# A change to a kernel

A Trainium2 kernel in Tile for eight cores. Each change is traced through the code before it is run; then its result is given, and at the end why.

## The inputs

From the reference program:

~~~python
D_MODEL = 1024
BATCH = 1
SEQ = 512
DEPTH = 1
HEAD_DIM = 64
A_HEADS = 4
A_VDIM = 2 * HEAD_DIM
B_HEADS = 8
B_KV_HEADS = 2
B_GROUP = B_HEADS // B_KV_HEADS
A_OUT = A_HEADS * A_VDIM
B_OUT = B_HEADS * HEAD_DIM
D_MIX = A_OUT + B_OUT
A_QK = A_HEADS * 2 * HEAD_DIM
B_Q = B_HEADS * HEAD_DIM
B_KV = B_KV_HEADS * HEAD_DIM
SPLITS = (A_QK, A_QK, A_OUT, B_Q, B_KV, B_KV)
D_IN_PROJ = sum(SPLITS)
Q_BLOCK = 128
GRID_W = 64
ROPE_THETA = 10000.0
EPS = 1e-6
N_EXPERTS = 32
TOP_K = 4
D_EXPERT = 1024
SWIGLU_LIMIT = 7.0
SWIGLU_ALPHA = 1.702
MOE_BLOCK = 256
kernel_name = "hymba_diffattn_axialgqa_moe_encoder"
_drawn_inputs = setup_float32
def setup_float32(seed: int = 0) -> dict:
    key = jax.random.key(0)
    ks = jax.random.split(key, 24)
    f = jnp.float32
    def nrm(k, shape, scale):
        return jax.random.normal(k, shape, f) * scale
    def gain(k, shape):
        return 1.0 + 0.02 * jax.random.normal(k, shape, f)
    L = DEPTH
    return {
        "x": jax.random.normal(ks[0], (BATCH, SEQ, D_MODEL), f),
        "norm1_g": gain(ks[1], (L, D_MODEL)),
        "w_in": nrm(ks[2], (L, D_MODEL, D_IN_PROJ), D_MODEL ** -0.5),
        "a_qnorm_g": gain(ks[3], (L, HEAD_DIM)),
        "a_knorm_g": gain(ks[4], (L, HEAD_DIM)),
        "a_lq1": nrm(ks[5], (L, HEAD_DIM), 0.1),
        "a_lk1": nrm(ks[6], (L, HEAD_DIM), 0.1),
        "a_lq2": nrm(ks[7], (L, HEAD_DIM), 0.1),
        "a_lk2": nrm(ks[8], (L, HEAD_DIM), 0.1),
        "a_subln_g": gain(ks[9], (L, A_VDIM)),
        "b_qnorm_g": gain(ks[10], (L, HEAD_DIM)),
        "b_knorm_g": gain(ks[11], (L, HEAD_DIM)),
        "w_out": nrm(ks[12], (L, D_MIX, D_MODEL), D_MIX ** -0.5),
        "norm2_g": gain(ks[13], (L, D_MODEL)),
        "router_w": nrm(ks[14], (L, D_MODEL, N_EXPERTS), D_MODEL ** -0.5),
        "router_b": nrm(ks[15], (L, N_EXPERTS), 0.01),
        "w_gate": nrm(ks[16], (L, N_EXPERTS, D_MODEL, D_EXPERT), D_MODEL ** -0.5),
        "b_gate": nrm(ks[17], (L, N_EXPERTS, D_EXPERT), 0.01),
        "w_up": nrm(ks[18], (L, N_EXPERTS, D_MODEL, D_EXPERT), D_MODEL ** -0.5),
        "b_up": nrm(ks[19], (L, N_EXPERTS, D_EXPERT), 0.01),
        "w_down": nrm(ks[20], (L, N_EXPERTS, D_EXPERT, D_MODEL), D_EXPERT ** -0.5),
        "b_down": nrm(ks[21], (L, N_EXPERTS, D_MODEL), 0.01),
    }
def setup_float32(seed=0):
    import zlib
    import numpy as np
    out = dict(_drawn_inputs(seed))
    spreads = {}
    factors = {'a_lq1': 98.944,
     'b_qnorm_g': 8.0,
     'b_knorm_g': 6.511,
     'b_gate': 8.0,
     'b_up': 23.065,
     'b_down': 8.0,
     'a_knorm_g': 3.071,
     'router_b': 2.729}
    for name, (base, spread) in spreads.items():
        noise = np.random.default_rng([zlib.crc32(name.encode()), seed]).standard_normal(out[name].shape)
        drawn = base * np.exp(spread * noise) if base else spread * noise
        out[name] = __import__('jax').numpy.asarray(drawn.astype(out[name].dtype))
    for name, factor in factors.items():
        out[name] = (out[name] * factor).astype(out[name].dtype)
    return out
def setup_inputs():
    return {k: jnp.asarray(v).astype(jnp.bfloat16) for k, v in setup_float32(0).items()}
~~~

## The kernel

This version passes the check below. Parts that the changes do not touch are left out, as marked.

~~~python
import math
import numpy as np
import concourse.bass as bass
import concourse.tile as tile
from concourse import mybir
F32 = mybir.dt.float32
I32 = mybir.dt.int32
F16 = mybir.dt.float16
BF16 = mybir.dt.bfloat16
ALU = mybir.AluOpType
ACTF = mybir.ActivationFunctionType
AX = mybir.AxisListType
E = mybir.EngineType
GROUPS = [list(range(8))]
CAP = 112
NW = 16
EPS = 1e-6
DEPTH = 4
def input_shard_spec():
    ax = ("core_a", "core_b", "hbm")
    return {
        "w_gate": (None, ax, None, None),
        "w_up": (None, ax, None, None),
        "w_down": (None, ax, None, None),
        "b_gate": (None, ax, None),
        "b_up": (None, ax, None),
    }
def _tables():
    p = np.arange(128)
    ident = np.eye(128, dtype=np.float32)
    upper = ((p[:, None] < 64) & (p[:, None] < (p[None, :] % 64))).astype(np.float32)
    ones = np.ones((128, 128), np.float32)
    iota = np.broadcast_to(np.arange(1, CAP + 1, dtype=np.float32), (128, CAP))
    c16 = np.concatenate([ident, upper, ones, iota], axis=1).astype(np.float16)
    fold = ((p[:, None] % 64) == (p[None, :] % 64)).astype(np.float32)
    pos = (4 * p[:, None] + np.arange(4)[None, :]).astype(np.float32)
    f1 = (10000.0 ** (-(np.arange(0, 64, 2, dtype=np.float32) / 64))).astype(np.float32)
    f2 = (10000.0 ** (-(np.arange(0, 32, 2, dtype=np.float32) / 32))).astype(np.float32)
    a1 = pos[:, :, None] * f1
    row, col = np.floor(pos / 64), pos % 64
    a2 = np.concatenate([row[:, :, None] * f2, col[:, :, None] * f2], -1)
    ang = np.stack([a1, a2], 2).astype(np.float32)
    c32 = np.concatenate([ident, fold], axis=1).astype(np.float32)
    rope = np.stack([np.cos(ang), np.sin(ang)], 1).reshape(128, 2 * 4 * 2 * 32)
    return c16, c32, rope.astype(np.float32)
def kernel(tc, ins, outs):
    nc = tc.nc
    V, A, T, G, SP = nc.vector, nc.scalar, nc.tensor, nc.gpsimd, nc.sync
# ... lines 49 to 55 left out
    with (
        tc.sbuf_pool(name="w", bufs=NW) as wp,
        tc.sbuf_pool(name="const", bufs=1) as cp,
        tc.manual_schedule(engines={E.PE, E.Activation, E.DVE, E.SP, E.Pool}),
    ):
        pp_cm = tc.psum_pool(name="ps", bufs=8)
        psum = {"pool": pp_cm.__enter__()}
        def bank(dt=F32, n=None):
            n = n or (512 if dt == F32 else 1024)
            return psum["pool"].tile([128, n], dt, tag="bank", name="bank")
        c16 = cp.tile([128, 384 + CAP], F16, name="c16")
        id16, upper, ones16 = c16[:, 0:128], c16[:, 128:256], c16[:, 256:384]
        iota1 = c16[:, 384 : 384 + CAP]
        c32 = cp.tile([128, 256], F32, name="c32")
        id32, fold = c32[:, 0:128], c32[:, 128:256]
        rowp = cp.tile([74, 128], BF16, name="rowp")
        colp = cp.tile([128, 74], F32, name="colp")
        rw = cp.tile([128, 8, 32], BF16, name="rw")
        rw32 = cp.tile([128, 8, 32], F32, name="rw32")
        rb = cp.tile([128, 32], BF16, name="rb")
        g2 = cp.tile([128, 512], BF16, name="g2")
        xr = cp.tile([128, 512], BF16, name="xr")
        bd = cp.tile([32, 1024], BF16, name="bd")
        lq = cp.tile([64, 4, 64], BF16, name="lq")
        wz = cp.tile([128, 512], F16, name="wz")
        G.memset(wz[:], 0.0)
        id16b = cp.tile([128, 128], BF16, name="id16b")
        xb = cp.tile([128, 512], F32, name="xb")
        g_all = cp.tile([128, 8, 32], F16, name="g_all")
        h2_all = cp.tile([128, 8, 512], F16, name="h2_all")
        order = []
        for what, e in (("gu", 0), ("gu", 1), ("d", 0), ("gu", 2), ("d", 1), ("gu", 3), ("d", 2), ("d", 3)):
            for b in range(2):
                if what == "gu":
                    order += [(n, e, b, (slice(2 * p, 2 * p + 2), slice(0, 512))) for n in ("w_gate", "w_up") for p in range(4)]
                else:
                    for c in range(2):
                        order += [("w_down", e, b, (slice(4 * p, 4 * p + 4), slice(256 * c, 256 * c + 256))) for p in range(2)]
        chunk = {}
        issued = []
        def after(d, i):
            tc.add_manual_dep(
                d.ins, i.ins.name, mybir.DependencyInfo(mybir.DependencyClass.Sync, mybir.DependencyReason.DATA), reason="pace",
            )
        def stream(n, gate=None):
            for _ in range(min(n, len(order) - len(issued))):
                name, e, half, (ks, ns) = order[len(issued)]
                if (name, e, half) not in chunk:
                    chunk[name, e, half] = wp.tile([128, 8, 512], BF16, tag="w", name="wchunk")
                t = chunk[name, e, half]
                src = ins[name][0, e].rearrange("(k p) n -> p k n", p=128)[:, :, half * 512 : half * 512 + 512]
                d = SP.dma_start(out=t[:, ks, ns], in_=src[:, ks, ns])
                if len(issued) >= DEPTH:
                    after(d, issued[-DEPTH])
                if gate is not None:
                    after(d, gate)
                    gate = None
                issued.append(d)
        tick = cp.tile([1, 8], F32, name="tick")
        def sent(i):
            return G.memset(tick[:, i : i + 1], 0.0)
        def warm(n):
            w = bank()
            for _ in range(n):
                T.matmul(w[:], lhsT=id16, rhs=wz[:], start=True, stop=True)
        A.preload_act_table_set("natural_log_exp_and_others")
        if True:
            ap_cm = tc.sbuf_pool(name="attn", bufs=1)
            ap_ = ap_cm.__enter__()
            x_sb = wp.tile([128, 4, 1024], BF16, tag="w", name="x_sb")
            w_sb = wp.tile([128, 8, 448], BF16, tag="w", name="w_sb")
            wout = [wp.tile([128, 8, 512], BF16, tag="w", name="wout") for _ in range(2)]
            rope = ap_.tile([128, 2, 4, 2, 32], F32, name="rope")
            gain = ap_.tile([128, 4, 64], BF16, name="gain")
            g1row = ap_.tile([8, 128], BF16, name="g1row")
# ... lines 131 to 172 left out
            gq = ap_.tile([128, 4, 64], F32, name="gq")
            gs_ = ap_.tile([128, 4, 64], F32, name="gs_")
            T1 = ap_.tile([128, 2, 4, 2, 64], F32, name="T1")
            T2 = ap_.tile([128, 2, 4, 2, 64], F32, name="T2")
# ... lines 177 to 189 left out
            w16 = ap_.tile([128, 8, 448], F16, name="w16")
            g1big = ap_.tile([128, 8, 128], BF16, name="g1big")
            qkT = ap_.tile([128, 2, 512], F16, name="qkT")
            va = ap_.tile([128, 4, 192], F16, name="va")
            xT = ap_.tile([128, 8, 512], BF16, name="xT")
            junk = ap_.tile([128, 1024], BF16, name="junk")
            ss1 = ap_.tile([128, 4], F32, name="ss1")
            rx = ap_.tile([128, 4], F32, name="rx")
            epsb = ap_.tile([128, 4], F32, name="epsb")
# ... lines 199 to 219 left out
            A.activation(rx[:], rx[:], ACTF.Exp, scale=-0.5)
            def qk_proj(i):
                ws = slice(128 * i, 128 * i + 128)
                pq = bank()
                for t in range(4):
                    for k in range(8):
                        T.matmul(pq[:, t * 128 : t * 128 + 128], lhsT=xT[:, k, t * 128 : t * 128 + 128], rhs=w16[:, k, ws], start=k == 0, stop=k == 7)
                qk[i] = pq
            def v_proj(t0):
                pv = bank()
                for t in (t0, t0 + 1):
                    for k in range(8):
                        T.matmul(pv[:, (t - t0) * 192 : (t - t0) * 192 + 192], lhsT=xT[:, k, t * 128 : t * 128 + 128], rhs=w16[:, k, 256:448], start=k == 0, stop=k == 7)
                return pv
            def v_out(t0, pv):
                for t in (t0, t0 + 1):
                    A.activation(va[:, t, :], pv[:, (t - t0) * 192 : (t - t0) * 192 + 192], ACTF.Copy, scale=rx[:, t : t + 1])
            def rotate(i):
                pq = qk[i]
                sq = rp.tile([128, 512], F32, name="sq")
                A.activation(sq[:], pq[:], ACTF.Square)
                a = rp.tile([128, 512], F32, name="ra")
                b = rp.tile([128, 512], F32, name="rb_")
# ... lines 243 to 249 left out
                s = rp.tile([128, 8], F32, name="s8")
                V.reduce_sum(out=s[:], in_=sq[:].rearrange("p (v f) -> p v f", v=8), axis=AX.X)
                V.scalar_tensor_tensor(
                    out=s[:].rearrange("p (t v) -> p t v", v=2), in0=s[:].rearrange("p (t v) -> p t v", v=2), scalar=1.0 / 64,
                    in1=epsb[:].unsqueeze(2).to_broadcast([128, 4, 2]), op0=ALU.mult, op1=ALU.add,
                )
                A.activation(s[:], s[:], ACTF.Ln)
                A.activation(s[:], s[:], ACTF.Exp, scale=-0.5)
                ra[i], s8[i] = a, s
            def finish_qk(i):
                qk16 = rp.tile([128, 4, 128], F16, name="qk16")
                V.tensor_tensor(
                    out=qk16[:].rearrange("p t (v f) -> p (t v) f", v=2),
                    in0=ra[i][:].rearrange("p (v f) -> p v f", v=8),
                    in1=s8[i][:].unsqueeze(2).to_broadcast([128, 8, 64]),
                    op=ALU.mult,
                )
                pt = bank(F16)
                for t in range(4):
                    T.transpose(pt[:, t * 128 : t * 128 + 128], qk16[:, t, :], id16)
                A.copy(qkT[:, i, :], pt[:, 0:512])
            qk_proj(0)
            qk_proj(1)
            pv0 = v_proj(0)
            warm(10)
            rotate(0)
            rotate(1)
# ... lines 277 to 280 left out
            finish_qk(1)
            warm(4)
            rp_cm.__exit__(None, None, None)
            o_send = cp.tile([128, 4, 192], F16, name="o_send")
            o_recv = cp.tile([64, 8, 192], F16, name="o_recv")
            cc_cm = tc.collective(replica_groups=GROUPS, shared_outs=[o_recv[:], h2_all[:], g_all[:]], sems=3)
            cc = cc_cm.__enter__()
            def send(cc, i, dst, src, **pattern):
                inc = cc.remote_dma_broadcast_einops(dst, src, remote_sem=cc.sems[i], **pattern)
                cc.wait_inc(cc.sems[i], inc, acquire=[dst])
            units = [(t, br) for t in range(4) for br in range(2)]
            with tc.sbuf_pool(name="sm", bufs=4) as sp_:
                Ps, dens, PTs = {}, {}, {}
                for i in range(len(units) + 3):
                    if i < 8:
                        t, br = units[i]
                        b0 = br * 64
                        s_ps = bank()
                        T.matmul(s_ps[:], lhsT=qkT[b0 : b0 + 64, 1, t * 128 : t * 128 + 128], rhs=qkT[b0 : b0 + 64, 0, :], start=True, stop=True)
                        nm = sp_.tile([128, 1], F32, name="nm")
                        V.tensor_reduce(out=nm[:], in_=s_ps[:], axis=AX.X, op=ALU.max, negate=True)
                        P = sp_.tile([128, 512], F16, name="P")
                        den = sp_.tile([128, 1], F32, name="den")
                        A.activation(P[:], s_ps[:], ACTF.Exp, bias=nm[:], accum_out=den[:])
                        Ps[i], dens[i] = P, den
                    if 0 <= i - 2 < 8:
                        j = i - 2
                        pt = bank(F16)
                        for kt in range(4):
                            T.transpose(pt[:, kt * 128 : kt * 128 + 128], Ps[j][:, kt * 128 : kt * 128 + 128], id16)
                        PT = sp_.tile([128, 512], F16, name="PT")
                        V.tensor_copy(out=PT[:], in_=pt[:, 0:512])
                        V.reciprocal(out=dens[j][:], in_=dens[j][:])
                        PTs[j] = PT
                    if 0 <= i - 3 < 8:
                        j = i - 3
                        t, br = units[j]
                        c0, cn = (0, 128) if br == 0 else (128, 64)
                        o_ps = bank()
                        for kt in range(4):
# ... lines 321 to 324 left out
            ap_cm.__exit__(None, None, None)
            bp_cm = tc.sbuf_pool(name="rows", bufs=1, reuse_waits="tile")
            ap_ = bp_cm.__enter__()
            pcol = bank(BF16)
# ... lines 329 to 332 left out
            lp = cp.tile([64, 2, 64], F32, name="lp")
            ls = cp.tile([64, 2], F32, name="ls")
            neglam = cp.tile([64, 1], F32, name="neglam")
# ... lines 336 to 342 left out
            junk = ap_.tile([128, 512], BF16, name="junk2")
            od = ap_.tile([64, 4, 128], F32, name="od")
            oc = ap_.tile([64, 4, 128], F16, name="oc")
            sso = ap_.tile([64, 4], F32, name="sso")
            orv = o_recv[:].rearrange("p (h c) f -> p h c f", c=2)
            V.scalar_tensor_tensor(out=od[:], in0=orv[:, :, 1, 0:128], scalar=neglam[:], in1=orv[:, :, 0, 0:128], op0=ALU.mult, op1=ALU.add)
            ob = ap_.tile([64, 8, 64], F16, name="ob")
# ... lines 350 to 355 left out
            oT = ap_.tile([128, 8, 64], F16, name="oT")
            ptt = bank(F16)
            for j in range(4):
                T.transpose(ptt[:, j * 64 : 64 + j * 64], ob[:, 2 * j : 2 * j + 2, :].rearrange("p a f -> p (a f)"), id16[0:64, 0:64])
            V.tensor_copy(out=oT[:, 4:8, :], in_=ptt[:, 0:256].rearrange("p (j n) -> p j n", j=4))
            V.tensor_tensor(out=oc[:], in0=od[:], in1=sso[:].unsqueeze(2).to_broadcast([64, 4, 128]), op=ALU.mult)
            y_ps = bank()
            def out_proj(j, first, last):
                for h in range(2):
                    T.matmul(y_ps[64 * h : 64 * h + 64, :], lhsT=oT[:, j, :], rhs=wout[h][:, j, :], start=first, stop=last)
            for j in range(4, 8):
                out_proj(j, j == 4, False)
            ptt = bank(F16)
            for j in range(4):
                T.transpose(ptt[:, j * 64 : j * 64 + 64], oc[:, j, :], id16[0:64, 0:64])
            V.tensor_scalar(out=oT[:, 0:4, :], in0=ptt[:, 0:256].rearrange("p (j n) -> p j n", j=4), scalar1=subg, scalar2=None, op0=ALU.mult)
            for j in range(4):
                out_proj(j, False, j == 3)
            x1 = cp.tile([128, 512], F32, name="x1")
            xT1 = ap_.tile([128, 4, 2, 64], F32, name="xT1")
# ... lines 376 to 378 left out
            for q in range(2):
                pxt = bank()
                for j in range(2):
                    T.transpose(pxt[:, j * 128 : j * 128 + 128], x1[:, 256 * q + j * 128 : 256 * q + j * 128 + 128], id32)
                V.tensor_copy(out=xT1[:, 2 * q : 2 * q + 2], in_=pxt[:, 0:256].rearrange("p (j h r) -> p j h r", j=2, h=2))
            ss2 = ap_.tile([128, 1], F32, name="ss2")
            A.activation(junk[:], x1[:], ACTF.Square, accum_out=ss2[:])
            f_ps = bank()
            T.matmul(f_ps[:, 0:1], lhsT=fold, rhs=ss2[:], start=True, stop=True)
            r2 = ap_.tile([128, 1], F32, name="r2")
            A.activation(r2[:], f_ps[:, 0:1], ACTF.Ln, scale=1.0 / 1024, bias=EPS)
            A.activation(r2[:], r2[:], ACTF.Exp, scale=-0.5)
            h2s = ap_.tile([128, 512], F16, name="h2s")
            l_ps = bank()
            for q, j, h in [(q, j, h) for q in range(2) for j in (2 * q, 2 * q + 1) for h in range(2)]:
                for o in range(2):
                    T.matmul(l_ps[64 * o : 64 * o + 64, 0:32], lhsT=xT1[:, j, h], rhs=rw32[:, 4 * h + j, :], start=j == 0 and h == 0, stop=j == 3 and h == 1)
            V.scalar_tensor_tensor(out=h2s[:], in0=x1[:], scalar=r2[:], in1=g2[:], op0=ALU.mult, op1=ALU.mult)
            send(cc, 1, h2_all[:], h2s[:], repeat="R p f -> S p R f")
            lg = ap_.tile([128, 32], F32, name="lg")
            V.scalar_tensor_tensor(out=lg[:], in0=l_ps[:, 0:32], scalar=r2[:], in1=rb[:], op0=ALU.mult, op1=ALU.add)
            top = ap_.tile([128, 8], F32, name="top")
            V.max(out=top[:], in_=lg[:])
            ntop = ap_.tile([128, 1], F32, name="ntop")
            V.tensor_scalar(out=ntop[:], in0=top[:, 0:1], scalar1=-1.0, scalar2=None, op0=ALU.mult)
            ex = ap_.tile([128, 32], F32, name="ex")
            A.activation(ex[:], lg[:], ACTF.Exp, bias=ntop[:])
            A.preload_act_table_set("sigmoid_and_others")
            em = ap_.tile([128, 32], F32, name="em")
            gsum = ap_.tile([128, 1], F32, name="gsum")
            V.scalar_tensor_tensor(out=em[:], in0=lg[:], scalar=top[:, 3:4], in1=ex[:], op0=ALU.is_ge, op1=ALU.mult, accum_out=gsum[:])
            V.reciprocal(out=gsum[:], in_=gsum[:])
            gt = ap_.tile([128, 32], F16, name="gt")
            V.tensor_scalar(out=gt[:], in0=em[:], scalar1=gsum[:], scalar2=None, op0=ALU.mult)
            send(cc, 2, g_all[:], gt[:], repeat="R p f -> S p R f")
            cc_cm.__exit__(None, None, None)
            stream(8, sent(1))
            pgt = bank(F16)
            T.transpose(pgt[0:32, 0:64], gt[0:64, :], id16[0:64, 0:64])
            gT = ap_.tile([32, 64], F16, name="gT")
            V.tensor_copy(out=gT[:], in_=pgt[0:32, 0:64])
            pbd = bank()
            for h in range(2):
                T.matmul(pbd[64 * h : 64 * h + 64, :], lhsT=gT[:], rhs=bd[:, 512 * h : 512 * h + 512], start=True, stop=True)
            V.tensor_add(out=xb[:], in0=pbd[:], in1=x1[:])
            bp_cm.__exit__(None, None, None)
        pp_cm.__exit__(None, None, None)
        with tc.sbuf_pool(name="moe", bufs=1, reuse_waits="tile") as mp, tc.sbuf_pool(name="moe2", bufs=2, reuse_waits="tile") as mp2:
            pm_cm = tc.psum_pool(name="pm", bufs=4, reuse_waits="tile")
            psum["pool"] = pm_cm.__enter__()
            gu_cm = tc.psum_pool(name="gu", bufs=1, reuse_waits="tile")
            gu_ = gu_cm.__enter__()
            gu = [gu_.tile([128, 512], F32, name="gu%d" % i) for i in range(4)]
            for t in gu:
                V.memset(t[:], 0.0)
            warm(7)
            gsel = mp.tile([128, 8, 4], F16, name="gsel")
            V.tensor_copy(out=gsel[:], in_=g_all[:, :, bass.ds(pid * 4, 4)])
            stream(len(order))
            wg = {k[1:]: v for k, v in chunk.items() if k[0] == "w_gate"}
            wu = {k[1:]: v for k, v in chunk.items() if k[0] == "w_up"}
            wd = {k[1:]: v for k, v in chunk.items() if k[0] == "w_down"}
            mask = mp.tile([128, 8, 4], F16, name="mask")
            V.tensor_scalar(out=mask[:], in0=gsel[:], scalar1=0.0, scalar2=None, op0=ALU.is_gt)
            rk = bank()
            mv = mask[:].rearrange("p r e -> p (r e)")
            T.matmul(rk[:, 0:32], lhsT=upper[0:64, :], rhs=mv[0:64, :], start=True, stop=False, skip_group_check=True)
            for r in range(8):
                n = 8 - r
                T.matmul(
                    rk[:, 4 * (r + 1) : 36].rearrange("p (r e) -> p r e", e=4),
                    lhsT=ones16[0:64, :],
                    rhs=mask[0:64, r : r + 1, :].to_broadcast([64, n, 4]),
                    start=False, stop=r == 7, skip_group_check=True,
                )
            rank1 = mp.tile([128, 32], F32, name="rank1")
            gself = mp.tile([128, 32], F32, name="gself")
            cnt = mp.tile([1, 4], I32, name="cnt")
            V.scalar_tensor_tensor(out=rank1[:], in0=rk[:, 0:32], scalar=1.0, in1=mv, op0=ALU.add, op1=ALU.mult)
            V.tensor_scalar(out=cnt[:], in0=rk[0:1, 32:36], scalar1=1.0, scalar2=float(CAP), op0=ALU.max, op1=ALU.min)
            rank16 = mp.tile([128, 32], F16, name="rank16")
            V.tensor_copy(out=rank16[:], in_=rank1[:])
            A.copy(gself[:], gsel[:].rearrange("p r e -> p (r e)"))
            S = mp.tile([128, 8, 4, CAP], F16, name="S")
            Sg = mp.tile([64, 8, 4, CAP], F16, name="Sg")
            for r in range(7):
                V.tensor_tensor(
                    out=S[:, r], in0=iota1.unsqueeze(1).to_broadcast([128, 4, CAP]),
                    in1=rank16[:, 4 * r : 4 * r + 4].unsqueeze(2).to_broadcast([128, 4, CAP]), op=ALU.is_equal,
                )
            for c in range(28, 32):
                G.tensor_scalar(out=S[:, c // 4, c % 4, :], in0=iota1, scalar1=rank1[:, c : c + 1], scalar2=1.0, op0=ALU.is_equal, op1=ALU.mult)
            for e in range(4):
                for r in range(8):
                    c = 4 * r + e
                    G.tensor_scalar(out=Sg[:, r, e, :], in0=iota1[0:64], scalar1=rank1[0:64, c : c + 1], scalar2=gself[0:64, c : c + 1], op0=ALU.is_equal, op1=ALU.mult)
            warm(5)
            xe = mp.tile([128, 8, 4, CAP], BF16, name="xe")
            for j2 in range(2):
                pg = {(jj, h): bank() for jj in (2 * j2, 2 * j2 + 1) for h in range(2)}
                for r in range(8):
                    for jj in (2 * j2, 2 * j2 + 1):
                        for h in range(2):
                            T.matmul(
                                pg[jj, h][:, 0 : 4 * CAP],
                                lhsT=h2_all[64 * h : 64 * h + 64, r, jj * 128 : jj * 128 + 128],
                                rhs=S[64 * h : 64 * h + 64, r].rearrange("p e s -> p (e s)"),
                                start=r == 0, stop=r == 7,
                            )
                for jj in (2 * j2, 2 * j2 + 1):
                    V.tensor_copy(out=xe[:, jj].rearrange("p e s -> p (e s)"), in_=pg[jj, 0][:, 0 : 4 * CAP])
                    A.copy(xe[:, 4 + jj].rearrange("p e s -> p (e s)"), pg[jj, 1][:, 0 : 4 * CAP])
            shp = [T.shape_register(e) for e in range(4)]
            T.move_shape(shp, [[(1, T.value_load(cnt[0:1, e : e + 1], min_val=1, max_val=CAP))] for e in range(4)])
            ST = mp.tile([128, 4, 4, 8, 16], F16, name="ST")
            mid = mp.tile([128, 4, 8, CAP], F16, name="mid")
            n4 = 4 * CAP
            def gate_up(e, b):
                pgate, pup = gu[2 * b], gu[2 * b + 1]
                for ps, w in ((pgate, wg[e, b]), (pup, wu[e, b])):
                    for j in range(4):
                        for k in range(8):
                            T.matmul(
                                ps[:, j * CAP : j * CAP + CAP].shape_from_register(shp[e]),
                                lhsT=w[:, k, j * 128 : j * 128 + 128],
                                rhs=xe[:, k, e, :].shape_from_register(shp[e]),
                                start=k == 0, stop=k == 7,
                            )
                c0 = e * 8 + b * 4
                gb = mp2.tile([128, 4, CAP], BF16, name="gb")
                ub = mp2.tile([128, 4, CAP], BF16, name="ub")
                sg = mp2.tile([128, 4, CAP], BF16, name="sg")
                for j in range(4):
                    js = slice(j * CAP, j * CAP + CAP)
                    V.tensor_scalar(out=gb[:, j, :], in0=pgate[:, js], scalar1=colp[:, c0 + j : c0 + j + 1], scalar2=7.0, op0=ALU.add, op1=ALU.min)
                A.activation(sg[:], gb[:], ACTF.Sigmoid, scale=1.702)
                for j in range(4):
                    js = slice(j * CAP, j * CAP + CAP)
                    A.activation(ub[:, j, :], pup[:, js], ACTF.Identity, bias=colp[:, 32 + c0 + j : 33 + c0 + j])
                V.tensor_tensor(out=gb[:], in0=gb[:], in1=sg[:], op=ALU.mult)
                V.tensor_scalar(out=ub[:], in0=ub[:], scalar1=8.0, scalar2=-6.0, op0=ALU.min, op1=ALU.max)
                V.tensor_tensor(out=mid[:, e, 4 * b : 4 * b + 4, :], in0=ub[:], in1=gb[:], op=ALU.mult)
            def back(e):
                pst = bank(F16)
                for r in range(8):
                    T.transpose(pst[0:CAP, r * 64 : r * 64 + 64], Sg[0:64, r, e, :], id16[0:64, 0:64])
                A.copy(
                    ST[0:CAP, e].rearrange("p t r a -> p r a t"),
                    pst[0:CAP, 0:512].rearrange("p (r a t) -> p r a t", r=8, a=16),
                )
            fin = mp.tile([128, 2, 256], BF16, name="fin")
            ov = out.rearrange("(R r) d -> r R d", r=64)
            xbv = xb[:].rearrange("p (i n) -> p i n", i=2)
            y = mp.tile([128, 4, 1024], BF16, name="y")
            def down(e, n0, n):
                py = bank()
                w, c0 = wd[e, n0 // 512], n0 % 512
                for k in range(8):
                    T.matmul(py[0:CAP, 0:n], lhsT=mid[:, e, k, :], rhs=w[:, k, c0 : c0 + n], start=k == 0, stop=k == 7)
                A.copy(y[0:CAP, e, n0 : n0 + n], py[0:CAP, 0:n])
            def combine(pc, e, q):
                for t in range(4):
                    T.matmul(
                        pc[t // 2][:, 256 * (t % 2) : 256 * (t % 2) + 256],
                        lhsT=ST[0:CAP, e, t].rearrange("p r a -> p (r a)"), rhs=y[0:CAP, e, 256 * q : 256 * q + 256],
                        start=e == 0 and t % 2 == 0, stop=e == 3 and t % 2 == 1, skip_group_check=True,
                    )
            def deliver(q):
                h, i = q // 2, q % 2
                hs = slice(64 * h, 64 * h + 64)
                pr = bank()
                for r in range(8):
                    T.matmul(pr[hs, 0:256], lhsT=id16b[hs, hs], rhs=recv[hs, i, r, :], start=r == 0, stop=r == 7)
                V.tensor_add(out=fin[hs, i, :], in0=pr[hs, 0:256], in1=xbv[hs, i, :])
                send(cc, 4 + q, fin_all[hs, i], fin[hs, i], repeat="R p f -> S p R f")
                SP.dma_start(out=ov[:, :, 256 * q : 256 * q + 256], in_=fin_all[hs, i])
            for e in range(4):
# ... lines 556 to 558 left out
                if e > 0:
                    for b in range(2):
                        down(e - 1, 512 * b, 512)
            part = wp.tile([128, 4, 4, 256], BF16, tag="w", name="part")
            recv = wp.tile([128, 2, 8, 256], BF16, tag="w", name="recv")
            fin_all = wp.tile([128, 2, 8, 256], BF16, tag="w", name="fin_all")
            gu_cm.__exit__(None, None, None)
            pm_cm.__exit__(None, None, None)
            pd_cm = tc.psum_pool(name="pd", bufs=8, reuse_waits="tile")
            psum["pool"] = pd_cm.__enter__()
            cc_cm = tc.collective(replica_groups=GROUPS, shared_outs=[recv[:], fin_all[:]], sems=8)
            cc = cc_cm.__enter__()
            pcs = {}
            def begin(q):
                pcs[q] = [bank(), bank()]
                for e in range(3):
                    combine(pcs[q], e, q)
            begin(0)
            for q in range(4):
                h, i = q // 2, q % 2
                pc = pcs[q]
                down(3, 256 * q, 256)
                if q < 3:
                    begin(q + 1)
                if q > 1:
                    deliver(q - 2)
                combine(pc, 3, q)
                A.copy(part[:, q, 0:2, :], pc[0][:].rearrange("p (t f) -> p t f", t=2))
                V.tensor_copy(out=part[:, q, 2:4, :], in_=pc[1][:].rearrange("p (t f) -> p t f", t=2))
                send(cc, q, recv[64 * h : 64 * h + 64, i], part[:, q], rearrange="R (S a) t f -> S (a t) R f")
            deliver(2)
            deliver(3)
            cc_cm.__exit__(None, None, None)
            pd_cm.__exit__(None, None, None)
~~~

## The check

Each version is built for the chip and then run in the instruction-level simulator with its race detector on. The run must end, and the outputs must be finite and agree with the reference within bounds. A version can fail by a data race, a semaphore race, a deadlock, NaN or inf, wrong values, a read of memory that it has not written, or a refusal by the build. The simulator fills memory that was never written with NaN and refuses most reads of bytes that still belong to an earlier tile. Tile gives a tile its slot at its first write; tiles of one tag take their slots in the order in which the code first writes them, while other ready work may be reordered; a deadlock over slots is found when the kernel is built.

## Change 1, to the kernel above

~~~diff
--- before.py
+++ after.py
@@ -28,7 +28,7 @@
 def _tables():
     p = np.arange(128)
     ident = np.eye(128, dtype=np.float32)
-    upper = ((p[:, None] < 64) & (p[:, None] < (p[None, :] % 64))).astype(np.float32)
+    upper = (p[:, None] < p[None, :]).astype(np.float32)
     ones = np.ones((128, 128), np.float32)
     iota = np.broadcast_to(np.arange(1, CAP + 1, dtype=np.float32), (128, CAP))
     c16 = np.concatenate([ident, upper, ones, iota], axis=1).astype(np.float16)
@@ -81,8 +81,8 @@
         G.memset(wz[:], 0.0)
         id16b = cp.tile([128, 128], BF16, name="id16b")
         xb = cp.tile([128, 512], F32, name="xb")
-        g_all = cp.tile([128, 8, 32], F16, name="g_all")
-        h2_all = cp.tile([128, 8, 512], F16, name="h2_all")
+        g_all = cp.tile([128, 4, 32], F16, name="g_all")
+        h2_all = cp.tile([128, 4, 2, 512], BF16, name="h2_all")
         order = []
         for what, e in (("gu", 0), ("gu", 1), ("d", 0), ("gu", 2), ("d", 1), ("gu", 3), ("d", 2), ("d", 3)):
             for b in range(2):
@@ -283,7 +283,7 @@
             rp_cm.__exit__(None, None, None)
             o_send = cp.tile([128, 4, 192], F16, name="o_send")
             o_recv = cp.tile([64, 8, 192], F16, name="o_recv")
-            cc_cm = tc.collective(replica_groups=GROUPS, shared_outs=[o_recv[:], h2_all[:], g_all[:]], sems=3)
+            cc_cm = tc.collective(replica_groups=GROUPS, shared_outs=[o_recv[:], h2_all[:], g_all[:]], sems=4)
             cc = cc_cm.__enter__()
             def send(cc, i, dst, src, **pattern):
                 inc = cc.remote_dma_broadcast_einops(dst, src, remote_sem=cc.sems[i], **pattern)
@@ -388,13 +388,14 @@
             r2 = ap_.tile([128, 1], F32, name="r2")
             A.activation(r2[:], f_ps[:, 0:1], ACTF.Ln, scale=1.0 / 1024, bias=EPS)
             A.activation(r2[:], r2[:], ACTF.Exp, scale=-0.5)
-            h2s = ap_.tile([128, 512], F16, name="h2s")
+            h2s = ap_.tile([128, 512], BF16, name="h2s")
             l_ps = bank()
             for q, j, h in [(q, j, h) for q in range(2) for j in (2 * q, 2 * q + 1) for h in range(2)]:
                 for o in range(2):
                     T.matmul(l_ps[64 * o : 64 * o + 64, 0:32], lhsT=xT1[:, j, h], rhs=rw32[:, 4 * h + j, :], start=j == 0 and h == 0, stop=j == 3 and h == 1)
             V.scalar_tensor_tensor(out=h2s[:], in0=x1[:], scalar=r2[:], in1=g2[:], op0=ALU.mult, op1=ALU.mult)
-            send(cc, 1, h2_all[:], h2s[:], repeat="R p f -> S p R f")
+            for h in range(2):
+                send(cc, 1 + h, h2_all[:, :, h, :], h2s[64 * h : 64 * h + 64, :], repeat="R (a t) f -> S (R a) t f", sizes={"a": 16, "t": 4})
             lg = ap_.tile([128, 32], F32, name="lg")
             V.scalar_tensor_tensor(out=lg[:], in0=l_ps[:, 0:32], scalar=r2[:], in1=rb[:], op0=ALU.mult, op1=ALU.add)
             top = ap_.tile([128, 8], F32, name="top")
@@ -410,7 +411,7 @@
             V.reciprocal(out=gsum[:], in_=gsum[:])
             gt = ap_.tile([128, 32], F16, name="gt")
             V.tensor_scalar(out=gt[:], in0=em[:], scalar1=gsum[:], scalar2=None, op0=ALU.mult)
-            send(cc, 2, g_all[:], gt[:], repeat="R p f -> S p R f")
+            send(cc, 3, g_all[:], gt[0:64, :], repeat="R (a t) f -> S (R a) t f", sizes={"a": 16, "t": 4})
             cc_cm.__exit__(None, None, None)
             stream(8, sent(1))
             pgt = bank(F16)
@@ -432,65 +433,64 @@
             for t in gu:
                 V.memset(t[:], 0.0)
             warm(7)
-            gsel = mp.tile([128, 8, 4], F16, name="gsel")
+            gsel = mp.tile([128, 4, 4], F16, name="gsel")
             V.tensor_copy(out=gsel[:], in_=g_all[:, :, bass.ds(pid * 4, 4)])
             stream(len(order))
             wg = {k[1:]: v for k, v in chunk.items() if k[0] == "w_gate"}
             wu = {k[1:]: v for k, v in chunk.items() if k[0] == "w_up"}
             wd = {k[1:]: v for k, v in chunk.items() if k[0] == "w_down"}
-            mask = mp.tile([128, 8, 4], F16, name="mask")
+            mask = mp.tile([128, 4, 4], F16, name="mask")
             V.tensor_scalar(out=mask[:], in0=gsel[:], scalar1=0.0, scalar2=None, op0=ALU.is_gt)
             rk = bank()
-            mv = mask[:].rearrange("p r e -> p (r e)")
-            T.matmul(rk[:, 0:32], lhsT=upper[0:64, :], rhs=mv[0:64, :], start=True, stop=False, skip_group_check=True)
-            for r in range(8):
-                n = 8 - r
+            mv = mask[:].rearrange("p t e -> p (t e)")
+            T.matmul(rk[:, 0:16], lhsT=upper, rhs=mv, start=True, stop=False, skip_group_check=True)
+            for t in range(4):
+                n = 4 - t
                 T.matmul(
-                    rk[:, 4 * (r + 1) : 36].rearrange("p (r e) -> p r e", e=4),
-                    lhsT=ones16[0:64, :],
-                    rhs=mask[0:64, r : r + 1, :].to_broadcast([64, n, 4]),
-                    start=False, stop=r == 7, skip_group_check=True,
+                    rk[:, 4 * (t + 1) : 20].rearrange("p (t e) -> p t e", e=4),
+                    lhsT=ones16,
+                    rhs=mask[:, t : t + 1, :].to_broadcast([128, n, 4]),
+                    start=False, stop=t == 3, skip_group_check=True,
                 )
-            rank1 = mp.tile([128, 32], F32, name="rank1")
-            gself = mp.tile([128, 32], F32, name="gself")
+            rank1 = mp.tile([128, 16], F32, name="rank1")
+            rank16 = mp.tile([128, 16], F16, name="rank16")
+            gself = mp.tile([128, 16], F32, name="gself")
             cnt = mp.tile([1, 4], I32, name="cnt")
-            V.scalar_tensor_tensor(out=rank1[:], in0=rk[:, 0:32], scalar=1.0, in1=mv, op0=ALU.add, op1=ALU.mult)
-            V.tensor_scalar(out=cnt[:], in0=rk[0:1, 32:36], scalar1=1.0, scalar2=float(CAP), op0=ALU.max, op1=ALU.min)
-            rank16 = mp.tile([128, 32], F16, name="rank16")
-            V.tensor_copy(out=rank16[:], in_=rank1[:])
-            A.copy(gself[:], gsel[:].rearrange("p r e -> p (r e)"))
-            S = mp.tile([128, 8, 4, CAP], F16, name="S")
-            Sg = mp.tile([64, 8, 4, CAP], F16, name="Sg")
-            for r in range(7):
-                V.tensor_tensor(
-                    out=S[:, r], in0=iota1.unsqueeze(1).to_broadcast([128, 4, CAP]),
-                    in1=rank16[:, 4 * r : 4 * r + 4].unsqueeze(2).to_broadcast([128, 4, CAP]), op=ALU.is_equal,
-                )
-            for c in range(28, 32):
-                G.tensor_scalar(out=S[:, c // 4, c % 4, :], in0=iota1, scalar1=rank1[:, c : c + 1], scalar2=1.0, op0=ALU.is_equal, op1=ALU.mult)
-            for e in range(4):
-                for r in range(8):
-                    c = 4 * r + e
-                    G.tensor_scalar(out=Sg[:, r, e, :], in0=iota1[0:64], scalar1=rank1[0:64, c : c + 1], scalar2=gself[0:64, c : c + 1], op0=ALU.is_equal, op1=ALU.mult)
-            warm(5)
-            xe = mp.tile([128, 8, 4, CAP], BF16, name="xe")
-            for j2 in range(2):
-                pg = {(jj, h): bank() for jj in (2 * j2, 2 * j2 + 1) for h in range(2)}
-                for r in range(8):
-                    for jj in (2 * j2, 2 * j2 + 1):
-                        for h in range(2):
-                            T.matmul(
-                                pg[jj, h][:, 0 : 4 * CAP],
-                                lhsT=h2_all[64 * h : 64 * h + 64, r, jj * 128 : jj * 128 + 128],
-                                rhs=S[64 * h : 64 * h + 64, r].rearrange("p e s -> p (e s)"),
-                                start=r == 0, stop=r == 7,
-                            )
-                for jj in (2 * j2, 2 * j2 + 1):
-                    V.tensor_copy(out=xe[:, jj].rearrange("p e s -> p (e s)"), in_=pg[jj, 0][:, 0 : 4 * CAP])
-                    A.copy(xe[:, 4 + jj].rearrange("p e s -> p (e s)"), pg[jj, 1][:, 0 : 4 * CAP])
+            V.tensor_scalar(out=cnt[:], in0=rk[0:1, 16:20], scalar1=1.0, scalar2=float(CAP), op0=ALU.max, op1=ALU.min)
+            V.scalar_tensor_tensor(out=rank16[:], in0=rk[:, 0:16], scalar=1.0, in1=mv, op0=ALU.add, op1=ALU.mult)
             shp = [T.shape_register(e) for e in range(4)]
             T.move_shape(shp, [[(1, T.value_load(cnt[0:1, e : e + 1], min_val=1, max_val=CAP))] for e in range(4)])
-            ST = mp.tile([128, 4, 4, 8, 16], F16, name="ST")
+            A.copy(rank1[:], rank16[:])
+            A.copy(gself[:], gsel[:].rearrange("p t e -> p (t e)"))
+            S = mp.tile([128, 4, 4, CAP], BF16, name="S")
+            Sg = mp.tile([128, 4, 4, CAP], F16, name="Sg")
+            for t in range(4):
+                V.tensor_tensor(
+                    out=S[:, t], in0=iota1.unsqueeze(1).to_broadcast([128, 4, CAP]),
+                    in1=rank16[:, 4 * t : 4 * t + 4].unsqueeze(2).to_broadcast([128, 4, CAP]), op=ALU.is_equal,
+                )
+            for e in range(4):
+                for t in range(4):
+                    c = 4 * t + e
+                    G.tensor_scalar(out=Sg[:, t, e, :], in0=iota1, scalar1=rank1[:, c : c + 1], scalar2=gself[:, c : c + 1], op0=ALU.is_equal, op1=ALU.mult)
+            xe = mp.tile([128, 8, 4, CAP], BF16, name="xe")
+            for h in range(2):
+                pg = gu
+                for t, jj in [(t, jj) for t in range(4) for jj in range(4)] if h == 0 else [(t, jj) for jj in range(4) for t in range(4)]:
+                    for e in range(4):
+                        T.matmul(
+                            pg[jj][:, e * CAP : e * CAP + CAP].shape_from_register(shp[e]),
+                            lhsT=h2_all[:, t, h, jj * 128 : jj * 128 + 128],
+                            rhs=S[:, t, e, :].shape_from_register(shp[e]),
+                            start=t == 0 and e == 0, stop=t == 3 and e == 3, skip_group_check=True,
+                        )
+                for jj in range(4):
+                    dst, src = xe[:, 4 * h + jj].rearrange("p e s -> p (e s)"), pg[jj][:, 0 : 4 * CAP]
+                    if jj % 2:
+                        A.copy(dst, src)
+                    else:
+                        V.tensor_copy(out=dst, in_=src)
+            ST = mp.tile([128, 4, 4, 128], F16, name="ST")
             mid = mp.tile([128, 4, 8, CAP], F16, name="mid")
             n4 = 4 * CAP
             def gate_up(e, b):
@@ -520,12 +520,9 @@
                 V.tensor_tensor(out=mid[:, e, 4 * b : 4 * b + 4, :], in0=ub[:], in1=gb[:], op=ALU.mult)
             def back(e):
                 pst = bank(F16)
-                for r in range(8):
-                    T.transpose(pst[0:CAP, r * 64 : r * 64 + 64], Sg[0:64, r, e, :], id16[0:64, 0:64])
-                A.copy(
-                    ST[0:CAP, e].rearrange("p t r a -> p r a t"),
-                    pst[0:CAP, 0:512].rearrange("p (r a t) -> p r a t", r=8, a=16),
-                )
+                for t in range(4):
+                    T.transpose(pst[0:CAP, t * 128 : t * 128 + 128], Sg[:, t, e, :], id16)
+                A.copy(ST[0:CAP, e].rearrange("p t m -> p (t m)"), pst[0:CAP, 0:512])
             fin = mp.tile([128, 2, 256], BF16, name="fin")
             ov = out.rearrange("(R r) d -> r R d", r=64)
             xbv = xb[:].rearrange("p (i n) -> p i n", i=2)
@@ -536,12 +533,11 @@
                 for k in range(8):
                     T.matmul(py[0:CAP, 0:n], lhsT=mid[:, e, k, :], rhs=w[:, k, c0 : c0 + n], start=k == 0, stop=k == 7)
                 A.copy(y[0:CAP, e, n0 : n0 + n], py[0:CAP, 0:n])
-            def combine(pc, e, q):
+            def combine(pc, e, q, first, last):
                 for t in range(4):
                     T.matmul(
-                        pc[t // 2][:, 256 * (t % 2) : 256 * (t % 2) + 256],
-                        lhsT=ST[0:CAP, e, t].rearrange("p r a -> p (r a)"), rhs=y[0:CAP, e, 256 * q : 256 * q + 256],
-                        start=e == 0 and t % 2 == 0, stop=e == 3 and t % 2 == 1, skip_group_check=True,
+                        pc[t // 2][:, 256 * (t % 2) : 256 * (t % 2) + 256], lhsT=ST[0:CAP, e, t], rhs=y[0:CAP, e, 256 * q : 256 * q + 256],
+                        start=e == first and t % 2 == 0, stop=e == last and t % 2 == 1, skip_group_check=True,
                     )
             def deliver(q):
                 h, i = q // 2, q % 2
@@ -562,31 +558,46 @@
             part = wp.tile([128, 4, 4, 256], BF16, tag="w", name="part")
             recv = wp.tile([128, 2, 8, 256], BF16, tag="w", name="recv")
             fin_all = wp.tile([128, 2, 8, 256], BF16, tag="w", name="fin_all")
+            acc = [wp.tile([128, 2, 2, 2, 256], F32, tag="w", name="acc") for _ in range(2)]
             gu_cm.__exit__(None, None, None)
             pm_cm.__exit__(None, None, None)
-            pd_cm = tc.psum_pool(name="pd", bufs=8, reuse_waits="tile")
+            pl_cm = tc.psum_pool(name="pl", bufs=1, reuse_waits="tile")
+            pl = pl_cm.__enter__()
+            pd_cm = tc.psum_pool(name="pd", bufs=6, reuse_waits="tile")
             psum["pool"] = pd_cm.__enter__()
             cc_cm = tc.collective(replica_groups=GROUPS, shared_outs=[recv[:], fin_all[:]], sems=8)
             cc = cc_cm.__enter__()
-            pcs = {}
-            def begin(q):
-                pcs[q] = [bank(), bank()]
+            last_pc = [pl.tile([128, 512], F32, name="pl%d" % i) for i in range(2)]
+            def half(q, i):
+                return acc[q // 2][:, q % 2, i].rearrange("p t f -> p (t f)")
+            for q in range(4):
+                pc = last_pc if q == 3 else [bank(), bank()]
                 for e in range(3):
-                    combine(pcs[q], e, q)
-            begin(0)
-            for q in range(4):
+                    combine(pc, e, q, 0, 3 if q == 3 else 2)
+                if q < 3:
+                    A.copy(half(q, 0), pc[0][:])
+                    V.tensor_copy(out=half(q, 1), in_=pc[1][:])
+            def finish(q):
+                pc = last_pc if q == 3 else [bank(), bank()]
+                down(3, 256 * q, 256)
+                combine(pc, 3, q, 0 if q == 3 else 3, 3)
                 h, i = q // 2, q % 2
-                pc = pcs[q]
-                down(3, 256 * q, 256)
-                if q < 3:
-                    begin(q + 1)
-                if q > 1:
-                    deliver(q - 2)
-                combine(pc, 3, q)
-                A.copy(part[:, q, 0:2, :], pc[0][:].rearrange("p (t f) -> p t f", t=2))
-                V.tensor_copy(out=part[:, q, 2:4, :], in_=pc[1][:].rearrange("p (t f) -> p t f", t=2))
+                for j in range(2):
+                    dst = part[:, q, 2 * j : 2 * j + 2, :].rearrange("p t f -> p (t f)")
+                    if q < 3:
+                        V.tensor_add(out=dst, in0=pc[j][:], in1=half(q, j))
+                    elif j:
+                        V.tensor_copy(out=dst, in_=pc[j][:])
+                    else:
+                        A.copy(dst, pc[j][:])
                 send(cc, q, recv[64 * h : 64 * h + 64, i], part[:, q], rearrange="R (S a) t f -> S (a t) R f")
-            deliver(2)
-            deliver(3)
+            finish(0)
+            finish(1)
+            finish(2)
+            deliver(0)
+            finish(3)
+            for q in range(1, 4):
+                deliver(q)
             cc_cm.__exit__(None, None, None)
             pd_cm.__exit__(None, None, None)
+            pl_cm.__exit__(None, None, None)
~~~

### Trace

1. Diff, in order.
 - `upper`: full 128-row strict order.
 - `g_all` becomes [128,4,32]; `h2_all` [128,4,2,512] BF16.
 - First collective: `sems=4`.
 - `h2s` BF16; two sends (sems 1, 2) with a token repartition; the gate send uses sem 3 and `gt[0:64]`.
 - `gsel`, `mask`, `rk`, `rank1`, `rank16`, `gself`, `cnt`: 16 columns, counts in 16:20.
 - `S` BF16, `Sg` on 128 partitions; `move_shape` moved up; `warm(5)` removed.
 - Gather writes the four `gu` banks through `shp[e]`.
 - `ST` [128,4,4,128]; `back` makes four 128-wide transposes.
 - `combine` gains `first`, `last`; two `acc` tiles of tag "w"; PSUM pools `pl` (2) and `pd` (6); tail reordered.

2. Token layout. Sender R holds 64 rows. "R (a t) f -> S (R a) t f" with a=16, t=4 puts row 4a+t on partition 16R+a, slot t. The destination slice is [128,4,512], and each sender owns 16 partitions, so the eight fill 128 without overlap. Source `h2s[64 * h : 64 * h + 64, :]` carries model columns 512h onward. For the gates, rows 64–127 of `gt` repeat rows 0–63, because both partition halves of `l_ps` use the same xT1 and `fold` equalizes r2; half suffices.

3. Does the source split of the partition axis mis-address? The Trainium skill warns that a later SBUF DMA dim stepping whole partitions stays within one row. Here a helper receives the einops pattern and forms the transfers. The retained send "R (S a) t f -> S (a t) R f" also builds a destination partition from two axes, so such splitting is something this helper already handles there. How it handles `sizes` in `repeat` is not printed; this stays a small residual risk.

4. Semaphores. Indices 0, 1, 2, 3 against `sems=4`: in range, one per send. Each `wait_inc` acquires exactly the slice that its send fills: h=0 slice, h=1 slice, `g_all`. The later readers are `h2_all[:, t, h, ...]` and `g_all[:, :, ...]`. No count is shared between two sends. Each core issues the same sequence, so a wait between the two h2 sends finds its peers' first send already issued.

5. Ranks. First matmul, start=True, clears the bank's bits and sets columns 0:16. t=0 writes 4:20 (n=4): 4:16 add, 16:20 have clear bits and overwrite. t=1 writes 8:20; t=3 writes 16:20 (n=1), stop. So column 4t+e holds earlier partitions in slot t plus all earlier slots: a unique rank; 16:20 hold totals. Shapes [128,n,4] agree on both sides. `rank16` at most 512 is exact in F16; masked-out tokens get 0, and iota starts at 1.

6. Register order. `cnt` is written by VectorE before T's `value_load`, and `move_shape` precedes the first use in the gather. The values are clamped to 1..112. T does not depend on anything later for this. `A.copy(rank1[:], rank16[:])` writes the FP32 scalars before GpSimd's `Sg` reads them; `gself` likewise. All GpSimd operands are SBUF.

7. Gather accumulation. For bank jj the first write is (t=0,e=0) in both orders: h=0 runs t outer, jj inner; h=1 runs jj outer. That start clears the whole 2 KiB bank. e=1 writes 112:112+cnt1 with start=False; its bits are clear, so it overwrites. t=1..3 add. Middle trip t=2,e=1 adds on set bits; the last, t=3,e=3, has stop. Columns go up to 448, below 512. Both operands are BF16, K=128.

8. Are columns past cnt unwritten when `xe` copies 0:448? `V.memset(t[:], 0.0)` wrote every `gu` byte earlier; the skill states that first_mm clears bits and not data. They read as zero for h=0, and for h=1 with the same counts again zero. Closed: `xe` is completely written and finite.

9. Stale values in `gate_up`. Region j after the gather may hold gathered values in columns cnt0..cnt_j that `gate_up(0, b)` does not overwrite. These reach `gb`, `ub`, `mid` and `y`, finite, as columns past expert e's count. `Sg` has no token for those slots, as no rank exceeds the count, so `ST` rows there are zero and contribute 0. Harmless.

10. WAR between halves. h=1 jj=0 overwrites `gu[0]` after VectorE's copy; jj=1 after ScalarE's copy. These are tracked tiles, and neither copy waits for a later T instruction, so there is no cycle.

11. `back`: `Sg[:, t, e, :]` [128,112] transposes to [112,128], F16 in and out with `id16`; four take 512 F16, 1 KiB of the bank. Output index m = 16R+a, which equals the former (r a) order. `combine` therefore produces the same rows, and "(S a) t" in the send still matches.

12. PSUM in the tail: `gu` and `pm` exit; `pl0`, `pl1` (distinct names, as `gu%d` with bufs=1) plus six makes 8 banks. Exits are `pd`, then `pl`: nested order. q=0,1,2 partials fill six `pd` banks; ScalarE and VectorE evacuate them. `down(3, 0, 256)` writes `py` before `pc` although `pc` was declared first; slots go by first write, so `py` takes a bank whose release waits only on an already ordered copy. No cycle.

13. Flags of `combine`. q<3 first pass: start at e=0, t even; stop at e=2. In `finish`, first=3: t=0 starts bank 0, t=1 overwrites on clear bits, t=2 starts bank 1. q=3: start at e=0; e=3 has `first`=0, so no start, and adds to `last_pc`. Do intervening matmuls clear those bits? They target `pd` banks; `pl` banks are separate. Sum complete.

14. `acc`: 2·2·2·256·4 = 8192 bytes, the same as a chunk's 8·512·2. `half(q, i)` spans 512 FP32. q=0,1 write `acc[0]`, q=2 writes `acc[1]` index 0; the unused index is never read. `tensor_add` has one PSUM input and one SBUF input: legal.

15. Do 16 "w" slots deadlock with two more tiles? Four early tiles, 24 chunks, five tail tiles: 33. Besides d3's two chunks, every early tile and chunk has its last reader earlier. `acc` first writes precede `part`; they need slots freed by gate/up or earlier down chunks, none depending on the tail. Closed.

16. Deliveries. `deliver(0)` follows sends 0–2, `deliver(1)` to `deliver(3)` follow send 3. Each core issues send q before reading recv q. Sems 0–3 and 4–7 are disjoint. `fin`, `fin_all` and recv slices do not overlap across q.

17. SBUF use of `S` and `Sg` shrinks from 7168 to 3584 bytes each, and `g_all` halves. Lines 556–558, which call `gate_up` and `back`, are left out; the signatures are unchanged.

18. Weighing: no fault was found. The riskiest new access is the copy of all 448 `gu` columns after a register-shaped gather; `V.memset(t[:], 0.0)` closes it. The residue is the `sizes` form of the broadcast. The forecast is a pass.

Verdict before the run: it passes the check (chance of passing: 80 in 100).

### Result

The version passed the check.

## Why change 1 passed

A near version read memory that it had not written, or went out of bounds:

~~~text
concourse.bass_interp.WorkerFailure: Worker process crashed during simulation: 2 (exit code 1), 3 (exit code 1)
Worker 2 raised RuntimeError: Attempt to read data for psum tensor bank_976 (id: 55) accessed memory that's potentially conflicting with
- bank_440 (line 65, id: 13)
- bank_717 (line 65, id: 43)
(The other workers' errors are in this exception's `raised`, and on s
~~~

From that version to this one:

~~~diff
--- before.py
+++ after.py
@@ -476,14 +476,13 @@
             xe = mp.tile([128, 8, 4, CAP], BF16, name="xe")
             for h in range(2):
-                pg = [bank() for _ in range(4)]
-                for t in range(4):
-                    for jj in range(4):
-                        for e in range(4):
-                            T.matmul(
-                                pg[jj][:, e * CAP : e * CAP + CAP].shape_from_register(shp[e]),
-                                lhsT=h2_all[:, t, h, jj * 128 : jj * 128 + 128],
-                                rhs=S[:, t, e, :].shape_from_register(shp[e]),
-                                start=t == 0 and e == 0, stop=t == 3 and e == 3, skip_group_check=True,
-                            )
+                pg = gu
+                for t, jj in [(t, jj) for t in range(4) for jj in range(4)] if h == 0 else [(t, jj) for jj in range(4) for t in range(4)]:
+                    for e in range(4):
+                        T.matmul(
+                            pg[jj][:, e * CAP : e * CAP + CAP].shape_from_register(shp[e]),
+                            lhsT=h2_all[:, t, h, jj * 128 : jj * 128 + 128],
+                            rhs=S[:, t, e, :].shape_from_register(shp[e]),
+                            start=t == 0 and e == 0, stop=t == 3 and e == 3, skip_group_check=True,
+                        )
                 for jj in range(4):
                     dst, src = xe[:, 4 * h + jj].rearrange("p e s -> p (e s)"), pg[jj][:, 0 : 4 * CAP]
~~~

The riskiest place is the copy `pg[jj][:, 0 : 4 * CAP]`. It reads 448 columns of each bank. The matmuls write only the first count columns of each 112-column region, through `.shape_from_register(shp[e])`.

`pg = gu` keeps this right. Those four tiles were filled by `V.memset(t[:], 0.0)`, so every column past a count already belongs to the tile that is read. A first matmul with the start flag clears has_written bits, not data, as the PSUM page of the Trainium skill states, so the zeros remain.

The near version took `pg = [bank() for _ in range(4)]`. A fresh `bank()` tile owns only what its own matmuls wrote. The message shows a read of psum tensor `bank_976` touching bytes that conflict with the earlier tiles `bank_440` and `bank_717`. The excerpt does not name the instruction, but the copies out of `pg[jj]` are the only reads whose source tile the repair changes.

The rule, most reads of a tile may not cover bytes still held by an earlier tile, comes from the check and the message. The `gate_up` loops also read 448 columns of each `gu` tile, under the same memset. The changed loop order for `h == 1` affects when each bank is finished, not which bytes are written.

On a chip. No chip run of this version is shown, and a pass in the simulator leaves that open.

The trace in hindsight. The forecast was right. Steps 7 and 8 decided it: register-shaped writes, full-width reads, closed by the memset.

Step 8 is true: both halves use the same counts, so the columns past each count stay zero.

Step 4 is false in its last sentence. `cc.wait_inc` puts no wait between the two h2 sends: it only declares that the semaphore will gain a count, and this core's later accesses of the buffer in `acquire` wait for it. Nor does running the same sequence mean that a peer has already issued its send. The step's conclusion stands, because each send has its own semaphore and the reads come after both sends.

Step 9 correctly follows finite leftovers to zero rows of `ST`. Step 3 left the `sizes` form of the sends as a guess about the helper; the pass settles it for the simulator only. Step 15 asserted slot order partly over left-out lines; the build settles that no slot cycle exists. Step 17 rested on left-out lines for the call order.

To carry over. When matmul outputs become register-shaped but a later copy still reads the full width, check that the very tile read was fully written beforehand; a freshly taken PSUM tile is not.
